# A change to a kernel

A Trainium2 kernel in raw Bass. Each change is traced through the code before it is run; then its result is given, and at the end why.

## The inputs

From the reference program:

~~~python
D_MODEL = 2048
BATCH = 1
SEQ = 256
DEPTH = 1
HY_WIDTH = D_MODEL // 2
HY_ORDER = 2
FILT_EMB = 33
FILT_BANDS = (FILT_EMB - 1) // 2
FILT_HIDDEN = 64
MIN_DECAY = math.log(1e-2) / 1.5
MAX_DECAY = math.log(1e-2) / 0.3
SG_CHUNK = 128
SG_GROUPS = 8
SG_WIDTH = D_MODEL // 2
SG_HEAD_DIM = SG_WIDTH // SG_GROUPS
N_HY_COLS = 3 * HY_WIDTH
N_SG_COLS = 2 * SG_WIDTH
N_GATE_COLS = 2 * D_MODEL
N_IN = N_HY_COLS + N_SG_COLS + N_GATE_COLS
N_EXPERT_GROUPS = 4
EXPERTS_PER_GROUP = 4
N_EXPERTS = N_EXPERT_GROUPS * EXPERTS_PER_GROUP
TOP_K_INNER = 2
D_EXPERT = D_MODEL // 4
EPS = 1e-6
kernel_name = 'hybrid_hyena_sgu_hmoe_encoder'
~~~

The reference program's inputs, by name, type and shape:

~~~text
x: float32 [1, 256, 2048]
g_mix: float32 [1, 2048]
w_in: float32 [1, 2048, 9216]
b_in: float32 [1, 9216]
conv_w: float32 [1, 3, 3072]
conv_b: float32 [1, 3072]
filt_w1: float32 [1, 33, 64]
filt_b1: float32 [1, 64]
filt_w2: float32 [1, 64, 64]
filt_b2: float32 [1, 64]
filt_w3: float32 [1, 64, 4096]
filt_freq: float32 [1, 64]
hy_skip: float32 [1, 2, 1024]
sg_ln_g: float32 [1, 1024]
sg_ln_b: float32 [1, 1024]
sg_w: float32 [1, 8, 128, 128]
sg_b: float32 [1, 8, 128]
w_hy_out: float32 [1, 1024, 2048]
w_sg_out: float32 [1, 1024, 2048]
w_out: float32 [1, 2048, 2048]
g_ffn: float32 [1, 2048]
w_rg: float32 [1, 2048, 4]
b_rg: float32 [1, 4]
w_re: float32 [1, 4, 2048, 4]
b_re: float32 [1, 4, 4]
w_gate: float32 [1, 16, 2048, 512]
w_up: float32 [1, 16, 2048, 512]
w_down: float32 [1, 16, 512, 2048]
g_final: float32 [2048]
~~~

## The kernel

This version passes the check below. Parts that the changes do not touch are left out, as marked.

~~~python
import math
from contextlib import ExitStack
import concourse.bass as bass
from concourse import mybir
F32 = mybir.dt.float32
F32R = mybir.dt.float32r
I32 = mybir.dt.int32
ACT = mybir.ActivationFunctionType
ALU = mybir.AluOpType
AX = mybir.AxisListType.X
P = 128
L = 256
TB = L // P
D = 2048
KD = D // P
W = D // 2
CT = W // P
N = 512
HALVES = W // N
C_U = 3 * W
C_GHY = 5 * W
C_GSG = 7 * W
EMB, HID = 33, 64
GROUPS, PER = 4, 4
FE = D // 4
CAP = 128
EPS = 1e-6
UK = 2
RAW, SPLIT = 8, 4
MAGIC = 1.5 * 2.0 ** 23
PI_HI = 6.28125
PI_LO = 2.0 * math.pi - PI_HI
GATHER_AT, GATHER_BANK = [81, 84, 87, 90], [3, 0, 1, 3]
GATE_AT = [0] + [16 + 24 * e for e in range(PER - 1)]
DOWN_AT = [32 + 24 * e for e in range(PER - 1)] + [88]
A8, B8, C8, D8, E8, M8 = 0, 4, 10, 16, 22, 26
def static_le(value, bound):
    return isinstance(value, int) and value <= bound
def build(nc, x, w_in, w_hy_out, w_sg_out, w_out, w_gate, w_up, w_down, b_in, filt_w3, hy_skip,
          ln_g, ln_b, g_ffn, g_final, b_router,
          g_mix_c, conv_w_c, conv_b_c, b_hy_c, filt_w1, filt_w2, filt_vec, sg_w_t, sg_b_t, w_router,
          zpos, decay, dft, idft, ident_in, before_in, ones_in, slots_in, rank_in, out):
    ctx = ExitStack()
    with ctx:
        def sb(name, shape, dt=F32):
            return ctx.enter_context(nc.sbuf_tensor(name, shape, dt))
        def sem(name):
            return ctx.enter_context(nc.semaphore(name))
# ... lines 49 to 63 left out
        ident = sb("ident", [P, P])
        before = sb("before", [P, P])
        ones = sb("ones", [P, P])
        slots = sb("slots", [P, CAP])
        rank = sb("rank", [P, TB, 4])
        bias = sb("bias", [P, 2, N])
        conv_w = sb("conv_w", [P, 3 * CT, 3])
        conv_b = sb("conv_b", [P, 3 * CT])
        b_hy = sb("b_hy", [P, 3 * CT])
        g_mix = sb("g_mix", [P, KD])
        fvec = sb("fvec", [P, 4])
        sgb = sb("sgb", [P, CT])
        wr = sb("wr", [P, KD, 20])
        brt = sb("brt", [P, TB, 20])
        stat = sb("stat", [P, 64])
        var = sb("var", [P, 4, TB])
        rstd = sb("rstd", [P, 4, TB])
        minus_half = sb("minus_half", [P, TB])
        (x_tok,), (prod_y, k_resp), (zt, zpad), (x2_tok,) = region(
            "region_x", TB * D,
            [("x_tok", [P, TB, D], F32)],
            [("prod_y", [P, 4, N], F32), ("k_resp", [P, 4, N], F32)],
            [("zt", [P, TB, N], F32), ("zpad", [P, 4, L + 2], F32)],
            [("x2_tok", [P, TB, D], F32)])
# ... lines 88 to 96 left out
        sil, prod, perm, perm_t, _, y_hi, y_lo, act_hi, act_lo = moe
        (dft_f, dft_i, dec, w3s, hp_skip), (lng, lnb, sgw), filt_mem, (gl_row,) = region(
# ... lines 99 to 102 left out
            [("filt_a", [P, L], F32), ("filt_b", [P, L], F32), ("filt_c", [P, L], F32), ("w1s", [EMB, HID], F32),
             ("w2s", [HID, P], F32), ("zp", [EMB, L], F32)],
            [("gl_row", [P, D], F32)])
        filt_a, filt_b, filt_c, w1s, w2s, zp = filt_mem
        vt = z_all[:, 0]
        a2 = sb("a2", [P, 2, L])
        sig = sb("sig", [P, TB, N])
        oh = sb("oh", [P, 12, TB, 4])
        posi = sb("posi", [P, 9, TB])
        comb = sb("comb", [P, TB, 4])
        combg = sb("combg", [P, 4])
        lesel = sb("lesel", [P, TB, 16])
        logits = sb("logits", [P, TB, 20])
        rounds = sb("rounds", [P, 1], I32)
# ... lines 117 to 122 stand in the diff
            "conv_done", "dve_order", "f_arg", "f_mm", "f_sin", "filt_in", "filt_mm", "ga_hi", "ga_lo", "ga_mm",
            "gelu_done", "gf_in", "gl_in", "h3_in_0", "h3_in_1", "h_ev_act", "h_ev_dve", "h_ready", "h_tr",
            "h_norm", "half_in", "hsd_ready", "inv_mm", "k_mm", "k_ready", "ln_done", "m_hi", "m_lo", "m_t", "merged_ready",
# ... lines 126 to 133 stand in the diff
                self.eng, self.s, self.base, self.k = eng, s, 0, 0
            def link(self, ins):
                ins.then_inc(self.s, 1)
                self.k += 1
                self.eng.wait_ge(self.s, self.base + self.k)
            def enter(self, base):
                self.base, self.k = base, 0
        feat_hi_k = feat_hi[:].rearrange("p (k t) -> p k t", k=KD)
        feat_lo_k = feat_lo[:].rearrange("p (k t) -> p k t", k=KD)
# ... lines 143 to 146 left out
        xg_hi = mid_hi[:].rearrange("p (k s) -> p k s", k=KD)
        xg_lo = mid_lo[:].rearrange("p (k s) -> p k s", k=KD)
        wide_t = wide[:].rearrange("p (b d) -> p b d", b=TB)
        vt_c = vt.rearrange("p (c t) -> p c t", c=CT)
        z_flat = z_all[:].rearrange("p r n -> p (r n)")
        def pair(c):
            return bank[:, 2 * (c % 2):2 * (c % 2) + 2, :]
        block = ctx.enter_context(nc.Block())
        @block.sync
        def _(sp):
            def load(idx8, u, src):
                n = 8 * idx8 + u - RAW + 1
                if not static_le(n, 0):
                    sp.wait_ge(lo_done, n)
                sp.dma_start(raw[:, u % RAW], src).then_inc(ld[u % RAW], 16)
# ... lines 162 to 169 stand in the diff
                if c >= 2:
                    sp.wait_ge(S["biased"], c - 1)
                bias_chunk(c % 2, C_U + c * N)
                for u in range(8):
                    load(A8 + c, u, win[u, :, :, C_U + c * N:C_U + (c + 1) * N])
# ... lines 175 to 177 left out
            with sp.Fori(2, 6) as c:
                for u in range(8):
                    load(B8 + c, u, win[u, :, :, bass.ds((c - 2) * N, N)])
            def gate_turns(p8, col, proj, biased):
                with sp.Fori(1, 3) as o:
                    for h in range(2):
                        sp.wait_ge(S["biased"], 2 * o + (biased + h - 3))
                        at = sp.snap((2 * o + h) * N)
# ... lines 186 to 192 left out
            sp.wait_ge(S["ot_ready"], 5)
            for b in range(TB):
                sp.dma_start(x2_tok[:, b], x[0, b * P:(b + 1) * P]).then_inc(S["x_again"], 16)
# ... lines 196 to 198 left out
            def expert(i8, pos, e, kinds):
                for kind in kinds:
                    if kind in "gu":
                        w = (w_gate if kind == "g" else w_up)[0]
                        for u in range(8):
                            src = w[bass.ds(e, 1), u * UK * P:(u + 1) * UK * P, :].rearrange(
# ... lines 205 to 207 left out
                    else:
                        for c in range(4):
                            for u in range(2):
                                src = w_down[0][bass.ds(e, 1), u * UK * P:(u + 1) * UK * P,
# ... lines 212 to 223 left out
            sp.wait_ge(S["route_ready"], 1)
# ... lines 225 to 228 left out
            for b in range(TB):
                sp.wait_ge(S["y_out"], b + 1)
                sp.dma_start(out[0, b * P:(b + 1) * P], wide_t[:, b]).then_inc(S["out_done"], 16)
            sp.wait_ge(S["out_done"], 16 * TB)
        @block.gpsimd
        def _(pool):
            pool.memset(minus_half[:], -0.5).then_inc(S["half_in"], 1)
            pool.wait_ge(S["half_in"], 1)
            for n in range(4):
                pool.wait_ge(S["var_ready"], n + 1)
                pool.tensor_tensor(rstd[:, n], var[:, n], minus_half[:], ALU.pow).then_inc(S["rstd_ready"], 1)
        @block.scalar
        def _(act):
            order = Order(act, S["act_order"])
            def split_hi(i8, u, nxt=None):
                act.wait_ge(ld[u % RAW], 16 * (i8 + u // RAW) + 16)
                n = 8 * i8 + u - SPLIT + 1
                if not static_le(n, 0):
                    act.wait_ge(unit_done, n)
                nc.scalar.activation(w_hi[:, u % SPLIT], raw[:, u % RAW], ACT.Copy).then_inc(hi_done, 1)
            def splits(i8, lo_, hi_, hooks={}):
                for u in range(lo_, hi_):
# ... lines 251 to 281 stand in the diff
                                     ACT.Gelu).then_inc(S["gelu_done"], 1)
# ... lines 283 to 293 stand in the diff
                    act.wait_ge(S["conv_done"], c)
                for j in range(4):
                    ins = nc.scalar.activation(zpad[:, j, 1:L + 1], bank[:, 4 + j // 2, (j % 2) * L:(j % 2 + 1) * L],
                                               ACT.Identity, bias=b_hy[:, bass.ds(4 * c + j, 1)])
                ins.then_inc(S["zpad_ready"], 1)
            def mix_evac_hi():
                act.wait_ge(S["ysg_t"], 1)
                for q in range(4):
                    nc.scalar.activation(mid_hi[:, q * N:(q + 1) * N], bank[:, 4 + q], ACT.Copy).then_inc(S["ysg_hi"], 1)
            def ln_load():
                act.wait_ge(S["a2_ready"], 1)
                act.dma_start(lng[:], ln_g.partition_broadcast(P)).then_inc(S["sg_in"], 16)
                act.dma_start(lnb[:], ln_b.partition_broadcast(P)).then_inc(S["sg_in"], 16)
                act.dma_start(sgw[:], sg_w_t).then_inc(S["sg_in"], 16)
            def table_load():
# ... lines 309 to 316 stand in the diff
                for p in range(2):
                    splits(B8 + 2 * h + p, 4, 12, {6: [lambda: z_bias(2 * h + p - 1)],
                                                   11: [lambda: z_evac(2 * h + p, p)]})
            z_bias(5)
            def h3_load(o, h):
                w3v = filt_w3[0].rearrange("h (d o n) -> d h o n", d=2, o=2)
                for d in range(2):
                    act.dma_start(w3s[d * HID:(d + 1) * HID, :],
# ... lines 325 to 328 left out
            def v_evac(o):
                for q in range(4):
                    act.wait_ge(S["v_t"], 4 * o + q + 1)
                    c, b = 4 * (q // 2), q % 2
                    nc.scalar.activation(v_tok[:, b, c * P:(c + 4) * P], bank[:, 4 + q], ACT.Copy
                                         ).then_inc(S["vtok_ready"], 1)
            def k_evac(s):
                act.wait_ge(S["k_mm"], s + 1)
                for q in range(2):
                    ins = nc.scalar.activation(k_resp[:, 2 * q:2 * q + 2], bank[:, 4 + 2 * q:6 + 2 * q], ACT.Copy)
                ins.then_inc(S["k_ready"], 1)
            def sigmoid(n):
                act.wait_ge(S["biased"], n + 5)
                nc.scalar.activation(sig[:], sig[:], ACT.Sigmoid).then_inc(S["sig_ready"], 1)
# ... lines 343 to 357 left out
            nc.scalar.activation(yhy_hi[:], vt, ACT.Copy).then_inc(S["yhy_hi_s"], 1)
            def m_evac(n, dst):
                act.wait_ge(S["m_t"], n + 1)
                for q in range(2):
                    ins = nc.scalar.activation(dst[:, q * N:(q + 1) * N], bank[:, 4 + q], ACT.Copy)
                ins.then_inc(S["m_hi"], 1)
# ... lines 364 to 368 left out
            act.wait_ge(S["yhy_lo_s"], 1)
            act.dma_start(gf_row[:], g_ffn.partition_broadcast(P)).then_inc(S["gf_in"], 16)
            act.wait_ge(S["h3_in_0"], 192)
            act.dma_start(gl_row[:], g_final.partition_broadcast(P)).then_inc(S["gl_in"], 16)
            m_evac(2, feat_hi[:, 2 * N:4 * N])
            def square(c):
                act.wait_ge(S["x_mid"], c + 1)
                for b in range(TB):
                    nc.scalar.activation(sig[:, b], x2_tok[:, b, c * N:(c + 1) * N], ACT.Square,
                                         accum_out=stat[:, 48 + 4 * b + c:49 + 4 * b + c]).then_inc(S["sumsq2"], 1)
            def h_evac(c):
                act.wait_ge(S["h_tr"], c + 1)
                nc.scalar.activation(h_t[:, 4 * c:4 * c + 2].rearrange("p k t -> p (k t)"), bank[:, 4],
                                     ACT.Copy).then_inc(S["h_ev_act"], 1)
# ... lines 383 to 387 left out
            square(3)
            h_evac(3)
            act.wait_ge(S["rstd_ready"], 3)
            act.wait_ge(S["h_tr"], 4)
# ... lines 392 to 397 stand in the diff
            nc.scalar.activation(oh[:, 1], oh[:, 0], ACT.Exp).then_inc(S["r_exp"], 1)
            act.wait_ge(S["r_m12"], 1)
            nc.scalar.activation(stat[:, 16:18], stat[:, 14:16], ACT.Exp).then_inc(S["r_exp2"], 1)
            def gather_evac(n, q, src):
                act.wait_ge(S["ga_mm"], 4 * n + q + 1)
# ... lines 403 to 413 stand in the diff
                    y_evac(q)
                def y_evac_here(q):
                    act.wait_ge(unit_done, 8 * i8 + (90 + 2 * q))
                    y_evac(q)
                def perm_evac():
                    act.wait_ge(S["perm_tr"], i + 1)
                    act.wait_ge(S["sc_mm"], 8 * i + 8)
                    nc.scalar.activation(perm_t[:], bank[:, 3, 0:L], ACT.Copy).then_inc(S["perm_t_s"], 1)
                def silu(e):
# ... lines 423 to 425 left out
                    else:
                        act.wait_ge(S["ga_lo"], 4 * i + 4)
                    nc.scalar.activation(sil[:], bank[:, 0], ACT.Silu).then_inc(S["silu_done"], 1)
                def act_split_hi(e):
# ... lines 430 to 432 left out
                    nc.scalar.activation(act_hi[:, e % 2], bank[:, 2], ACT.Copy).then_inc(S["act_hi_s"], 1)
# ... lines 434 to 449 left out
            y_evac(2)
            y_evac(3)
            act.wait_ge(S["moe_done"], 1)
            for b in range(TB):
                nc.scalar.activation(wide_t[:, b], x2_tok[:, b], ACT.Square,
                                     accum_out=stat[:, 20 + b:21 + b]).then_inc(S["sumsq3"], 1)
        @block.vector
        def _(dve):
# ... lines 458 to 460 left out
            def splits(i8, lo_, hi_, hooks={}):
                for u in range(lo_, hi_):
                    dve.wait_ge(hi_done, 8 * i8 + u + 1)
                    V.tensor_tensor(w_lo[:, u % SPLIT], raw[:, u % RAW], w_hi[:, u % SPLIT],
                                    ALU.subtract).then_inc(lo_done, 1)
                    for f in hooks.get(u, ()):
# ... lines 467 to 480 stand in the diff
                                     ALU.add, ALU.mult))
                link(V.tensor_scalar(filt_c[0:h], filt_b[0:h], 1.0 / (2.0 * math.pi), MAGIC, ALU.mult, ALU.add))
                link(V.tensor_scalar(filt_c[0:h], filt_c[0:h], MAGIC, None, ALU.subtract))
# ... lines 484 to 498 stand in the diff
                dve.wait_ge(S["gelu_done"], 4)
                for b in range(TB):
                    for s in range(2):
                        link(V.bn_stats(oh_flat[:, 6 * s:6 * s + 6], wide_t[:, b, W + s * N:W + (s + 1) * N]))
                    link(V.bn_aggr(stat[:, 8 + 2 * b:10 + 2 * b], oh_flat[:, 0:12]))
                V.tensor_scalar(var[:, 1], moments[:, :, 1], EPS, None, ALU.add).then_inc(S["var_ready"], 1)
            def layer_norm(b):
                dve.wait_ge(S["sg_in"], 48)
                dve.wait_ge(S["rstd_ready"], 2)
                v = wide_t[:, b, W:2 * W]
                link(V.tensor_scalar(v, v, moments[:, b, 0:1], rstd[:, 1, b:b + 1], ALU.subtract, ALU.mult))
                link(V.tensor_tensor(v, v, lng[:], ALU.mult))
                V.tensor_tensor(v, v, lnb[:], ALU.add).then_inc(S["ln_done"], 1)
            oh_flat = oh[:].rearrange("p a b c -> p (a b c)")
            def mix():
                dve.wait_ge(S["mix_done"], 1)
                for g in range(8):
                    V.scalar_tensor_tensor(wide_t[:, :, g * P:(g + 1) * P],
                                           bank[:, 4 + g // 2, (g % 2) * L:(g % 2 + 1) * L].rearrange(
                                               "p (b k) -> p b k", b=TB),
                                           sgb[:, g:g + 1], wide_t[:, :, g * P:(g + 1) * P],
                                           ALU.add, ALU.mult).then_inc(S["ysg"], 1)
            def mix_evac_lo():
                for q in range(4):
                    dve.wait_ge(S["ysg_hi"], q + 1)
                    V.tensor_tensor(mid_lo[:, q * N:(q + 1) * N], bank[:, 4 + q], mid_hi[:, q * N:(q + 1) * N],
                                    ALU.subtract).then_inc(S["ysg_lo"], 1)
            def conv(c):
                dve.wait_ge(S["zpad_ready"], c + 1)
                dst = z_flat[:, bass.ds(c * 4 * L, 4 * L)].rearrange("p (j t) -> p j t", j=4)
                w = conv_w[:, bass.ds(4 * c, 4), :]
                cb = conv_b[:, bass.ds(4 * c, 4)]
                for tap in range(3):
                    for j in range(4):
                        z = zpad[:, j, tap:tap + L]
                        if tap == 0:
                            ins = V.tensor_scalar(dst[:, j], z, w[:, j, 0:1], cb[:, j:j + 1], ALU.mult, ALU.add)
                        else:
                            ins = V.scalar_tensor_tensor(dst[:, j], z, w[:, j, tap:tap + 1], dst[:, j],
                                                         ALU.mult, ALU.add)
# ... lines 539 to 549 stand in the diff
                order.enter(k0 + 4 * (h - 1))
                for p in range(2):
                    splits(B8 + 2 * h + p, 4, 12, {6: [lambda: conv(2 * h + p - 1)]})
                assert order.k == 4
            order.enter(k0 + 8)
# ... lines 555 to 558 left out
            def h_evac(s, o, h):
                dve.wait_ge(S["filt_mm"], s + 1)
                dve.wait_ge(S[f"h3_in_{h}"], 64 * o + 64)
                link(V.tensor_tensor(prod_y[:, 0:2], bank[:, 4:6], dec[:], ALU.mult))
                link(V.tensor_tensor(prod_y[0:1, 0], prod_y[0:1, 0], hp_skip[:], ALU.add))
                V.tensor_tensor(prod_y[:, 2:4], bank[:, 6:8], dec[:], ALU.mult).then_inc(S["hsd_ready"], 1)
            def products(s):
                dve.wait_ge(S["u_mm"], s + 1)
# ... lines 567 to 569 left out
                link(V.tensor_tensor(prod_y[:, 0:2], uc, kc, ALU.mult))
                link(V.tensor_tensor(sig[:], us, ks, ALU.mult))
                link(V.tensor_tensor(prod_y[:, 0:2], prod_y[:, 0:2], sig[:], ALU.subtract))
                link(V.tensor_tensor(prod_y[:, 2:4], uc, ks, ALU.mult))
                link(V.tensor_tensor(sig[:], us, kc, ALU.mult))
                V.tensor_tensor(prod_y[:, 2:4], prod_y[:, 2:4], sig[:], ALU.add).then_inc(S["y_ready"], 1)
                dve.wait_ge(S["y_ready"], s + 1)
            def ot(s, o, h):
                dve.wait_ge(S["inv_mm"], s + 1)
                dst = z_flat[:, h * 4 * L:(h + 1) * 4 * L]
                src = bank[:, 4:6].rearrange("p b n -> p (b n)")
                V.tensor_tensor(dst, src, z_flat[:, bass.ds(o * CT * L + (CT + 4 * h) * L, 4 * L)],
                                ALU.mult).then_inc(S["ot_ready"], 1)
# ... lines 583 to 589 stand in the diff
                dst = wide_t[:, :, bass.ds(chunk * N, N)]
                if add:
                    link(V.tensor_tensor(sig[:], bank[:, 2:4], sig[:], ALU.mult))
                    V.tensor_tensor(dst, dst, sig[:], ALU.add).then_inc(S["merged_ready"], 1)
                else:
                    V.tensor_tensor(dst, bank[:, 2:4], sig[:], ALU.mult).then_inc(S["merged_ready"], 1)
            def gate_done(i8, u):
                dve.wait_ge(unit_done, 8 * i8 + u)
            def turn(i8, n0, t0, o, add, extra):
# ... lines 599 to 602 left out
                def p0():
                    gate_done(i8, 12)
                    merge(n0, 2 * o, add)
# ... lines 606 to 618 left out
            k0 = order.base + order.k
# ... lines 620 to 631 left out
            dve.wait_ge(S["yhy_hi_s"], 1)
            V.tensor_tensor(yhy_lo[:], vt, yhy_hi[:], ALU.subtract).then_inc(S["yhy_lo_s"], 1)
            def m_evac(n, hi, lo):
                dve.wait_ge(S["m_hi"], n + 1)
                for q in range(2):
                    ins = V.tensor_tensor(lo[:, q * N:(q + 1) * N], bank[:, 4 + q], hi[:, q * N:(q + 1) * N],
                                          ALU.subtract)
                ins.then_inc(S["m_lo"], 1)
# ... lines 640 to 643 left out
            def residual(c):
# ... lines 645 to 649 left out
                dst = x2_tok[:, :, cols]
                V.tensor_tensor(dst, bank[:, 2 * (c % 2):2 * (c % 2) + 2], dst, ALU.add).then_inc(S["x_mid"], 1)
                dve.wait_ge(S["x_mid"], c + 1)
                for b in range(TB):
                    ins = V.tensor_tensor(wide_t[:, b, cols], x2_tok[:, b, cols], gf_row[:, cols], ALU.mult)
# ... lines 655 to 672 left out
            for b in range(TB):
                ins = V.scalar_tensor_tensor(logits[:, b], bank[:, 6 + b, 0:20], rstd[:, 2, b:b + 1], brt[:, b],
# ... lines 675 to 688 left out
            def make_perm(i):
                pv = posi[:, bass.ds(i, 1), :].rearrange("p i b -> p (i b)")
                for b in range(TB):
                    ins = V.tensor_scalar(perm[:, b], slots[:], pv[:, b:b + 1], None, ALU.is_equal)
                ins.then_inc(S["perm_ready"], 1)
# ... lines 694 to 731 left out
            link(V.tensor_tensor(comb[:], comb[:], oh[:, 7], ALU.add))
            dve.sem_inc(S["route_ready"], 1)
            def gather_evac(n, q, src):
                dve.wait_ge(S["ga_hi"], 4 * n + q + 1)
                V.tensor_tensor(mid_lo[:, q * N:(q + 1) * N], bank[:, src], mid_hi[:, q * N:(q + 1) * N],
                                ALU.subtract).then_inc(S["ga_lo"], 1)
            def y_evac(n, q):
                dve.wait_ge(S["yg_hi"], 4 * n + q + 1)
                V.tensor_tensor(y_lo[:, q * N:(q + 1) * N], bank[:, 4 + q], y_hi[:, q * N:(q + 1) * N],
                                ALU.subtract).then_inc(S["yg_lo"], 1)
            def scatter_add(n, s, src):
                dve.wait_ge(S["sc_mm"], 8 * n + s + 1)
                dst = x2_tok[:, s % 2, (s // 2) * N:(s // 2 + 1) * N]
                V.tensor_tensor(dst, bank[:, src], dst, ALU.add).then_inc(S["sc_add"], 1)
            def combg_copy(n):
                dve.wait_ge(S["comb_mm"], n + 1)
# ... lines 748 to 758 stand in the diff
                    dve.wait_ge(unit_done, 8 * i8 + GATE_AT[e] + 16)
                    if e:
                        dve.wait_ge(S["act_t"], PER * i + e)
                    else:
                        dve.wait_ge(S["combg_s"], i + 1)
                    V.scalar_tensor_tensor(prod[:], bank[:, 1], combg[:, e:e + 1], sil[:],
                                           ALU.mult, ALU.mult).then_inc(S["prod_done"], 1)
                def act_split_lo(e):
                    dve.wait_ge(S["act_hi_s"], PER * i + e + 1)
                    V.tensor_tensor(act_lo[:, e % 2], bank[:, 2], act_hi[:, e % 2],
                                    ALU.subtract).then_inc(S["act_lo_s"], 1)
# ... lines 770 to 772 left out
                hooks = {1: [lambda: y_evac(i, 2)], 3: [lambda: y_evac(i, 3)], 60: [next_perm],
                         84: [lambda: combg_copy(i + 1)], 93: [lambda: y_evac(i + 1, 0)], 95: [lambda: y_evac(i + 1, 1)]}
# ... lines 775 to 800 left out
            dve.wait_ge(S["rstd_ready"], 4)
            for b in range(TB):
                V.scalar_tensor_tensor(wide_t[:, b], x2_tok[:, b], rstd[:, 3, b:b + 1], gl_row[:],
                                       ALU.mult, ALU.mult).then_inc(S["y_out"], 1)
        @block.tensor
        def _(pe):
            mm = nc.tensor.matmul
            def gemm(i8, u0, n, lhs, acc, hooks={}, rows=TB, start=True, stop=True, k0=0, kend=None):
                hi, lo = lhs
                for u in range(n):
                    pe.wait_ge(lo_done, 8 * i8 + u0 + u + 1)
                    s = (u0 + u) % SPLIT
                    for j in range(UK):
                        k = k0 + UK * u + j
                        first, last_k = start and u == 0 and j == 0, stop and u == n - 1 and j == UK - 1
                        for b in range(rows):
                            cols = slice(b * P, (b + 1) * P)
                            mm(acc[b], hi[:, k, cols], w_hi[:, s, j], start=first, stop=False)
                            mm(acc[b], hi[:, k, cols], w_lo[:, s, j], start=False, stop=False)
                            last = mm(acc[b], lo[:, k, cols], w_hi[:, s, j], start=False, stop=last_k)
                    last.then_inc(unit_done, 1)
                    for f in hooks.get(u0 + u, ()):
                        f()
                return last
            def acc(p):
                return [bank[:, 2 * p], bank[:, 2 * p + 1]]
# ... lines 827 to 852 stand in the diff
                pe.wait_ge(S["zpad_ready"], 1)
                pe.wait_ge(S["f_arg"], 2)
                for g in range(8):
                    last = mm(bank[:, 4 + g // 2, (g % 2) * L:(g % 2 + 1) * L].rearrange("p (b k) -> p b k", b=TB),
                              sgw[:, g], wide_t[:, :, W + g * P:W + (g + 1) * P], start=True, stop=True)
                last.then_inc(S["mix_done"], 1)
            def sgu_transpose():
                pe.wait_ge(S["ysg"], 8)
                for k in range(CT):
                    for b in range(TB):
                        last = nc.tensor.transpose(bank[:, 4 + k // 2, (k % 2) * L + b * P:(k % 2) * L + (b + 1) * P],
                                                   wide_t[:, b, k * P:(k + 1) * P], ident[:])
                last.then_inc(S["ysg_t"], 1)
            def z_transpose(c):
                pe.wait_ge(S["zt_ready"], c + 1)
                if isinstance(c, int) and c == 0:
                    pe.wait_ge(S["f_arg"], 2)
                else:
                    pe.wait_ge(S["zpad_ready"], c)
                    pe.wait_ge(S["ysg_lo"], 4)
                for j in range(4):
                    for b in range(TB):
                        last = nc.tensor.transpose(bank[:, 4 + j // 2, (j % 2) * L + b * P:(j % 2) * L + (b + 1) * P],
                                                   zt[:, b, j * P:(j + 1) * P], ident[:])
                last.then_inc(S["z_t"], 1)
            pe.wait_ge(S["biased"], 3)
            gemm(B8, 0, 8, feat, acc(0), {})
            pe.wait_ge(S["biased"], 4)
            gemm(B8 + 1, 0, 8, feat, acc(1), {1: [lambda: z_transpose(0)], 4: [sgu_mix]})
            sgu_transpose()
            with pe.Fori(1, 3) as h:
                for p in range(2):
                    pe.wait_ge(S["zt_ready"], 2 * h + p - 1)
                    gemm(B8 + 2 * h + p, 0, 8, feat, acc(p), {2: [lambda: z_transpose(2 * h + p - 1)]})
            z_transpose(5)
            def v_transpose(o):
                pe.wait_ge(S["ot_ready"], 2 * o + 1)
                for q in range(4):
                    c, b = 4 * (q // 2), q % 2
                    for j in range(4):
                        last = nc.tensor.transpose(bank[:, 4 + q, j * P:(j + 1) * P],
                                                   vt_c[:, c + j, b * P:(b + 1) * P], ident[:])
                    last.then_inc(S["v_t"], 1)
            def filt(s, o, h):
                pe.wait_ge(S["h3_in_%d" % h], 64 * o + 64)
                if h == 0:
                    pe.wait_ge(S["vtok_ready"], 4 * o + 4)
                else:
                    pe.wait_ge(S["ot_ready"], 2 * o + 2)
                for d in range(2):
                    for b in range(TB):
                        last = mm(bank[:, 4 + 2 * d + b], a2[:, d, b * P:(b + 1) * P], w3s[:], start=True, stop=True)
                last.then_inc(S["filt_mm"], 1)
            def transform(rhs_c, rhs_s):
                for f in range(4):
                    rhs = rhs_c if f < 2 else rhs_s
                    for b in range(TB):
                        last = mm(bank[:, 4 + f], dft_f[:, b, f * P:(f + 1) * P], rhs[b], start=b == 0, stop=b == TB - 1)
# ... lines 911 to 915 left out
            def spectrum(s, h):
                pe.wait_ge(S["k_ready"], s + 1)
                v = [v_tok[:, b, h * N:(h + 1) * N] for b in range(TB)]
                transform(v, v).then_inc(S["u_mm"], 1)
            def inverse(s):
                pe.wait_ge(S["y_ready"], s + 1)
                for j in range(4):
                    for f in range(4):
                        last = mm(bank[:, 4 + j // 2, (j % 2) * L:(j % 2 + 1) * L], prod_y[:, f, j * P:(j + 1) * P],
                                  dft_i[:, f], start=f == 0, stop=f == 3)
                last.then_inc(S["inv_mm"], 1)
            def turn(i8, n0, o, proj, hooks):
                pe.wait_ge(S["biased"], n0 + 4)
# ... lines 929 to 931 left out
                pe.wait_ge(S["biased"], n0 + 5)
# ... lines 933 to 935 left out
            pe.wait_ge(S["zt_ready"], 6)
            pe.wait_ge(S["ysg_lo"], 4)
# ... lines 938 to 948 left out
            def m_transpose(n, chunk):
                pe.wait_ge(S["yhy_lo_s"], 1)
                if not static_le(n, 0):
                    pe.wait_ge(S["m_lo"], n)
                for j in range(4):
                    for b in range(TB):
                        last = nc.tensor.transpose(bank[:, 4 + j // 2, (j % 2) * L + b * P:(j % 2) * L + (b + 1) * P],
                                                   wide_t[:, b, chunk * N + j * P:chunk * N + (j + 1) * P], ident[:])
                last.then_inc(S["m_t"], 1)
# ... lines 958 to 963 left out
            def h_transpose(c):
# ... lines 965 to 968 left out
                for j in range(4):
                    for b in range(TB):
                        k = 4 * c + j
                        last = nc.tensor.transpose(bank[:, 4 + j // 2, (j % 2) * L + b * P:(j % 2) * L + (b + 1) * P],
                                                   wide_t[:, b, k * P:(k + 1) * P], ident[:])
                last.then_inc(S["h_tr"], 1)
            def router(c):
                pe.wait_ge(S["h_ev_act"], c + 1)
                pe.wait_ge(S["h_ev_dve"], c + 1)
                for b in range(TB):
                    for k in range(4 * c, 4 * c + 4):
                        last = mm(bank[:, 6 + b, 0:20], h_t[:, k, b * P:(b + 1) * P], wr[:, k],
                                  start=k == 0, stop=k == KD - 1)
                return last
# ... lines 983 to 991 left out
            for c in range(4):
                if c >= 2:
                    pe.wait_ge(S["x_mid"], c - 1)
# ... lines 995 to 1002 left out
            router(3).then_inc(S["r_mm"], 1)
# ... lines 1004 to 1008 left out
            mm(bank[:, 2, 64:68], ones[:], oh[:, 2, 1], start=False, stop=True).then_inc(S["pos_mm"], 1)
            def gather(n, q, dst):
                for kk in range(4):
                    k = 4 * q + kk
                    for b in range(TB):
                        last = mm(bank[:, dst, kk * CAP:(kk + 1) * CAP], wide_t[:, b, k * P:(k + 1) * P], perm[:, b],
                                  start=b == 0, stop=b == TB - 1)
                last.then_inc(S["ga_mm"], 1)
            def comb_gather(n):
                pe.wait_ge(S["perm_ready"], n + 1)
                for b in range(TB):
                    last = mm(bank[:, 2, 0:4], perm[:, b], comb[:, b], start=b == 0, stop=b == TB - 1)
                last.then_inc(S["comb_mm"], 1)
# ... lines 1022 to 1032 left out
            def group(i8, i):
# ... lines 1034 to 1041 left out
                def act_transpose(e):
# ... lines 1043 to 1049 left out
                    for k in range(4):
                        last = nc.tensor.transpose(bank[:, 2, k * P:(k + 1) * P], prod[:, k * P:(k + 1) * P], ident[:])
# ... lines 1052 to 1065 left out
                def perm_transpose():
                    pe.wait_ge(S["sc_add"], 8 * i + 8)
                    for b in range(TB):
                        last = nc.tensor.transpose(bank[:, 3, b * P:(b + 1) * P], perm[:, b], ident[:])
# ... lines 1070 to 1130 left out
def kernel(**inputs):
# ... lines 1132 to 1141 left out
    laid.update(
        ln_g=a["sg_ln_g"], ln_b=a["sg_ln_b"], g_ffn=a["g_ffn"], g_final=a["g_final"][None],
        b_router=np.tile(np.concatenate([a["b_rg"][0], a["b_re"][0].reshape(-1)])[None], (1, TB)).reshape(1, TB, 20),
        g_mix_c=cols(a["g_mix"][0]),
        conv_w_c=np.stack([cols(a["conv_w"][0, j], vfirst) for j in range(3)], axis=-1),
        conv_b_c=cols(a["conv_b"][0], vfirst),
        b_hy_c=cols(a["b_in"][0, :3 * W], vfirst),
        filt_w1=a["filt_w1"],
        filt_w2=np.concatenate([a["filt_w2"][0]] * 2, axis=1),
        filt_vec=np.stack([np.tile(a["filt_freq"][0], 2), np.tile(a["filt_b1"][0], 2), np.tile(a["filt_b2"][0], 2),
                           np.repeat(np.array([1.0, -1.0], np.float32), HID)], axis=1),
        sg_w_t=a["sg_w"][0].transpose(2, 0, 1),
        sg_b_t=a["sg_b"][0].T,
        w_router=np.concatenate([a["w_rg"][0], a["w_re"][0].transpose(1, 0, 2).reshape(D, -1)], axis=1)
# ... lines 1156 to 1167 left out
~~~

## The check

Each version is built for the chip and then run in the instruction-level simulator with its race detector on. The run must end, and the outputs must be finite and agree with the reference within bounds. A version can fail by a data race, a semaphore race, a deadlock, NaN or inf, wrong values, a read of memory that it has not written, or a refusal by the build. The simulator fills memory that was never written with NaN and refuses most reads of bytes that still belong to an earlier tile.

## Change 1, to the kernel above

~~~diff
--- before.py
+++ after.py
@@ -117,6 +117,7 @@
         bank = ctx.enter_context(nc.psum_tensor("bank", [P, 8, N], F32))
         ld = [sem(f"weights_loaded_{i}") for i in range(RAW)]
         hi_done, lo_done, unit_done = sem("hi_done"), sem("lo_done"), sem("unit_done")
+        x_in = [sem(f"x_in_{c}") for c in range(D // N)]
         bias_in = [sem("bias_in_0"), sem("bias_in_1")]
         S = {n: sem(n) for n in (
             "a2_ready", "act_hi_s", "act_lo_s", "act_order", "act_t", "biased", "comb_mm", "combg_s", "consts_in",
@@ -126,8 +127,8 @@
             "mix_done", "moe_done", "oh_ready", "ot_ready", "out_done", "perm_ready", "perm_t_s",
             "perm_tr", "pos_mm", "prod_done", "r_exp", "r_exp2", "r_log", "r_m12", "r_mm", "route_ready",
             "rstd_ready", "sc_add", "sc_mm", "sg_in", "sig_ready", "silu_done", "sumsq", "sumsq2", "sumsq3",
-            "tables_in", "u_mm", "v_t", "var_ready", "vtok_ready", "x_again", "x_in", "x_mid", "xr", "xr_hi",
-            "xr_lo", "xr_t", "y_out", "y_ready", "yg_hi", "yg_lo", "yhy_hi_s", "yhy_lo_s", "ysg", "ysg_hi", "ysg_lo",
+            "ident_ready", "g_mix_in", "tables_in", "u_mm", "v_t", "var_ready", "vtok_ready", "x_again", "x_mid", "x_hi",
+            "x_lo", "x_t", "y_out", "y_ready", "yg_hi", "yg_lo", "yhy_hi_s", "yhy_lo_s", "ysg", "ysg_hi", "ysg_lo",
             "ysg_t", "z_t", "zpad_ready", "zt_ready")}
         class Order:
             def __init__(self, eng, s):
@@ -162,8 +163,9 @@
             def rows(w):
                 return w.rearrange("(u j p) n -> u p j n", j=UK, p=P)
             win, why, wsg, wo = rows(w_in[0]), rows(w_hy_out[0]), rows(w_sg_out[0]), rows(w_out[0])
-            for b in range(TB):
-                sp.dma_start(x_tok[:, b], x[0, b * P:(b + 1) * P]).then_inc(S["x_in"], 16)
+            for c in range(D // N):
+                sp.dma_start(x_tok[:, :, c * N:(c + 1) * N],
+                             x[0].rearrange("(b p) d -> p b d", p=P)[:, :, c * N:(c + 1) * N]).then_inc(x_in[c], 16)
             def bias_chunk(k, col):
                 sp.dma_start(bias[:, k], b_in[0:1, bass.ds(col, N)].partition_broadcast(P)).then_inc(bias_in[k], 16)
             for c in range(4):
@@ -251,31 +253,26 @@
                     split_hi(i8, u)
                     for f in hooks.get(u, ()):
                         f()
-            for dst, src in ((ident, ident_in), (g_mix, g_mix_c), (conv_w, conv_w_c), (conv_b, conv_b_c),
-                             (b_hy, b_hy_c), (fvec, filt_vec), (before, before_in), (ones, ones_in),
-                             (slots, slots_in), (rank, rank_in), (sgb, sg_b_t), (wr, w_router)):
-                act.dma_start(dst[:], src).then_inc(S["consts_in"], 16)
-            n_const = 12
-            act.dma_start(brt[:], b_router.partition_broadcast(P)).then_inc(S["consts_in"], 16)
-            n_const += 1
-            for dst, src in ((w1s, filt_w1[0]), (w2s, filt_w2), (zp, zpos)):
-                act.dma_start(dst[:], src).then_inc(S["filt_in"], 16)
-            act.wait_ge(S["x_in"], 16 * TB)
-            for b in range(TB):
-                nc.scalar.activation(wide_t[:, b], x_tok[:, b], ACT.Square,
-                                     accum_out=stat[:, b:b + 1]).then_inc(S["sumsq"], 1)
-            act.wait_ge(S["rstd_ready"], 1)
-            for b in range(TB):
-                nc.scalar.activation(wide_t[:, b], x_tok[:, b], ACT.Copy,
-                                     scale=rstd[:, 0, b:b + 1]).then_inc(S["xr"], 1)
-            act.wait_ge(S["consts_in"], 16 * n_const)
-            for q in range(KD // 2):
-                act.wait_ge(S["xr_t"], q + 1)
+            act.dma_start(ident[:], ident_in).then_inc(S["ident_ready"], 16)
+            act.dma_start(g_mix[:], g_mix_c).then_inc(S["g_mix_in"], 16)
+            def filter_load():
+                for dst, src in ((fvec, filt_vec), (w1s, filt_w1[0]), (w2s, filt_w2), (zp, zpos)):
+                    act.dma_start(dst[:], src).then_inc(S["filt_in"], 16)
+            def consts_load():
+                for dst, src in ((conv_w, conv_w_c), (conv_b, conv_b_c), (b_hy, b_hy_c), (sgb, sg_b_t),
+                                 (before, before_in), (ones, ones_in), (slots, slots_in), (rank, rank_in),
+                                 (wr, w_router), (brt, b_router.partition_broadcast(P))):
+                    act.dma_start(dst[:], src).then_inc(S["consts_in"], 16)
+            def x_evac(q):
+                act.wait_ge(S["x_t"], q + 1)
                 for j in range(2):
                     k = 2 * q + j
                     ins = nc.scalar.activation(feat_hi_k[:, k], bank[:, 4 + q % 4, j * L:(j + 1) * L], ACT.Copy,
                                                scale=g_mix[:, k:k + 1])
-                    ins.then_inc(S["xr_hi"], 1)
+                    ins.then_inc(S["x_hi"], 1)
+            def x_square(b):
+                nc.scalar.activation(wide_t[:, b], x_tok[:, b], ACT.Square,
+                                     accum_out=stat[:, b:b + 1]).then_inc(S["sumsq"], 1)
             def gelu(c):
                 act.wait_ge(S["biased"], c + 1)
                 nc.scalar.activation(wide_t[:, 0:2, bass.ds(c * N, N)], wide_t[:, 0:2, bass.ds(c * N, N)],
@@ -283,11 +280,11 @@
             def filter_sine(n, dst):
                 act.wait_ge(S["f_arg"], n)
                 nc.scalar.activation(dst, filt_c[0:HID if n == 1 else P], ACT.Sin).then_inc(S["f_sin"], 1)
-            filter_sine(1, filt_a[0:HID])
-            filter_sine(2, a2[:, 0])
             def z_evac(c, parity):
                 act.wait_ge(unit_done, 8 * (B8 + c) + 8)
-                nc.scalar.activation(zt[:], pair(parity), ACT.Copy).then_inc(S["zt_ready"], 1)
+                for b in range(TB):
+                    ins = nc.scalar.activation(zt[:, b], pair(parity)[:, b], ACT.Copy, scale=rstd[:, 0, b:b + 1])
+                ins.then_inc(S["zt_ready"], 1)
             def z_bias(c):
                 act.wait_ge(S["z_t"], c + 1)
                 if not static_le(c, 0):
@@ -309,8 +306,13 @@
                 act.wait_ge(S["mix_done"], 1)
                 act.dma_start(dft_f[:], dft).then_inc(S["tables_in"], 16)
                 act.dma_start(dft_i[:], idft).then_inc(S["tables_in"], 16)
+            act.wait_ge(S["g_mix_in"], 16)
+            x_evac(0)
             splits(A8, 0, 52, {
-                7: [ln_load], 12: [lambda: gelu(0)], 20: [lambda: gelu(1)], 28: [lambda: gelu(2)],
+                **{u: [lambda u=u: x_evac(u + 1)] for u in range(7)},
+                7: [filter_load, lambda: x_square(0)], 8: [lambda: x_square(1)], 9: [consts_load],
+                12: [lambda: gelu(0)], 14: [lambda: filter_sine(1, filt_a[0:HID])],
+                18: [lambda: filter_sine(2, a2[:, 0])], 22: [ln_load], 20: [lambda: gelu(1)], 28: [lambda: gelu(2)],
                 36: [lambda: gelu(3)], 43: [lambda: z_evac(0, 0)], 45: [lambda: z_bias(0)],
                 49: [table_load], 51: [lambda: z_evac(1, 1), mix_evac_hi]})
             with act.Fori(1, 3) as h:
@@ -392,6 +394,7 @@
             for b in range(TB):
                 nc.scalar.activation(wide_t[:, b], wide_t[:, b], ACT.Copy,
                                      scale=rstd[:, 2, b:b + 1]).then_inc(S["h_norm"], 1)
+            act.wait_ge(S["r_mm"], 1)
             nc.scalar.activation(perm_t[:, 0:P], ident[:], ACT.Copy, scale=0.0)
             nc.scalar.activation(perm_t[:, P:2 * P], ident[:], ACT.Copy, scale=0.0).then_inc(S["perm_t_s"], 1)
             act.wait_ge(S["r_log"], 1)
@@ -403,11 +406,11 @@
                 nc.scalar.activation(mid_hi[:, q * N:(q + 1) * N], bank[:, src], ACT.Copy).then_inc(S["ga_hi"], 1)
             def y_evac(q):
                 nc.scalar.activation(y_hi[:, q * N:(q + 1) * N], bank[:, 4 + q], ACT.Copy).then_inc(S["yg_hi"], 1)
+            for q in range(2):
+                nc.scalar.activation(y_hi[:, q * N:(q + 1) * N], x2_tok[:, 0, q * N:(q + 1) * N], ACT.Copy
+                                     ).then_inc(S["yg_hi"], 1)
             for q in range(4):
                 gather_evac(0, q, 4 + q)
-            act.wait_ge(S["ga_lo"], 4)
-            y_evac(0)
-            y_evac(1)
             def group(i8, i):
                 def y_evac_last(q):
                     act.wait_ge(unit_done, 8 * i8 + (2 * q - 6))
@@ -467,14 +470,15 @@
                         f()
             def mean_square(n, src):
                 V.tensor_scalar(var[:, n], src, 1.0 / D, EPS, ALU.mult, ALU.add).then_inc(S["var_ready"], 1)
-            dve.wait_ge(S["sumsq"], TB)
-            mean_square(0, stat[:, 0:2])
-            for q in range(KD // 2):
+            def x_evac(q):
+                dve.wait_ge(S["x_hi"], 2 * q + 2)
                 for j in range(2):
                     k = 2 * q + j
-                    dve.wait_ge(S["xr_hi"], 2 * q + 2)
                     V.scalar_tensor_tensor(feat_lo_k[:, k], bank[:, 4 + q % 4, j * L:(j + 1) * L], g_mix[:, k:k + 1],
-                                           feat_hi_k[:, k], ALU.mult, ALU.subtract).then_inc(S["xr_lo"], 1)
+                                           feat_hi_k[:, k], ALU.mult, ALU.subtract).then_inc(S["x_lo"], 1)
+            def x_norm():
+                dve.wait_ge(S["sumsq"], TB)
+                mean_square(0, stat[:, 0:2])
             def filter_arg(n, h, bcol):
                 dve.wait_ge(S["f_mm"], n)
                 link(V.tensor_scalar(filt_b[0:h], bank[0:h, 4, 0:L], fvec[0:h, bcol:bcol + 1], fvec[0:h, 0:1],
@@ -484,15 +488,16 @@
                 link(V.scalar_tensor_tensor(filt_b[0:h], filt_c[0:h], -PI_HI, filt_b[0:h], ALU.mult, ALU.add))
                 link(V.scalar_tensor_tensor(filt_b[0:h], filt_c[0:h], -PI_LO, filt_b[0:h], ALU.mult, ALU.add))
                 V.tensor_scalar(filt_c[0:h], filt_b[0:h], math.pi, -math.pi, ALU.min, ALU.max).then_inc(S["f_arg"], 1)
-            filter_arg(1, HID, 1)
-            filter_arg(2, P, 2)
-            dve.wait_ge(S["f_sin"], 2)
-            V.tensor_scalar(a2[:, 1], a2[:, 0], fvec[:, 3:4], None, ALU.mult).then_inc(S["a2_ready"], 1)
+            def filter_sign():
+                dve.wait_ge(S["f_sin"], 2)
+                V.tensor_scalar(a2[:, 1], a2[:, 0], fvec[:, 3:4], None, ALU.mult).then_inc(S["a2_ready"], 1)
             def sg_add(c, par):
                 dve.wait_ge(unit_done, 8 * (A8 + c) + 8)
                 dve.wait_ge(bias_in[par], 16 * (c // 2 + 1))
+                dve.wait_ge(S["rstd_ready"], 1)
                 for b in range(TB):
-                    ins = V.tensor_tensor(wide_t[:, b, c * N:(c + 1) * N], pair(par)[:, b], bias[:, par], ALU.add)
+                    ins = V.scalar_tensor_tensor(wide_t[:, b, c * N:(c + 1) * N], pair(par)[:, b],
+                                                 rstd[:, 0, b:b + 1], bias[:, par], ALU.mult, ALU.add)
                 ins.then_inc(S["biased"], 1)
             moments = stat[:, 8:12].rearrange("p (b m) -> p b m", m=2)
             def ln_moments():
@@ -539,11 +544,18 @@
                     if tap < 2:
                         link(ins)
                 ins.then_inc(S["conv_done"], 1)
-            link(V.memset(zpad[:, :, 0:1], 0.0))
-            link(V.memset(zpad[:, :, L + 1:L + 2], 0.0))
+            def pad_borders():
+                link(V.memset(zpad[:, :, 0:1], 0.0))
+                link(V.memset(zpad[:, :, L + 1:L + 2], 0.0))
             hooks = {8 * c + 11: [lambda c=c: sg_add(c, c % 2)] for c in range(4)}
-            hooks.update({37: [ln_moments], 39: [lambda: layer_norm(0)], 41: [lambda: layer_norm(1)],
+            hooks.update({32: [pad_borders], 37: [ln_moments], 39: [lambda: layer_norm(0)], 41: [lambda: layer_norm(1)],
                           45: [lambda: conv(0)], 47: [mix], 51: [mix_evac_lo]})
+            hooks.update({u: [lambda u=u: x_evac(u + 1)] for u in range(7)})
+            hooks[9] = [x_norm]
+            hooks[14] = [lambda: filter_arg(1, HID, 1)]
+            hooks[18] = [lambda: filter_arg(2, P, 2)]
+            hooks[20] = [filter_sign]
+            x_evac(0)
             splits(A8, 0, 52, hooks)
             k0 = order.base + order.k
             with dve.Fori(1, 3) as h:
@@ -583,7 +595,8 @@
             def gate_add(n, par, turn):
                 dve.wait_ge(bias_in[par], 16 * (turn + 3))
                 for b in range(TB):
-                    ins = V.tensor_tensor(sig[:, b], bank[:, b], bias[:, par], ALU.add)
+                    ins = V.scalar_tensor_tensor(sig[:, b], bank[:, b], rstd[:, 0, b:b + 1], bias[:, par],
+                                                 ALU.mult, ALU.add)
                 ins.then_inc(S["biased"], 1)
             def merge(n, chunk, add):
                 dve.wait_ge(S["sig_ready"], n + 1)
@@ -748,11 +761,12 @@
                 if not static_le(n, 0):
                     dve.wait_ge(S["prod_done"], PER * n)
                 V.tensor_copy(combg[:], bank[:, 2, 0:4]).then_inc(S["combg_s"], 1)
+            dve.wait_ge(S["r_mm"], 1)
+            for q in range(2):
+                V.tensor_copy(y_lo[:, q * N:(q + 1) * N], x2_tok[:, 0, q * N:(q + 1) * N]).then_inc(S["yg_lo"], 1)
             for q in range(4):
                 gather_evac(0, q, 4 + q)
             combg_copy(0)
-            y_evac(0, 0)
-            y_evac(0, 1)
             def group(i8, i):
                 def product(e):
                     dve.wait_ge(S["silu_done"], PER * i + e + 1)
@@ -827,26 +841,33 @@
             feat = (feat_hi_k, feat_lo_k)
             mid = (mid_hi_k, mid_lo_k)
             yhy = (yhy_hi_k, yhy_lo_k)
-            n_const = 13
-            pe.wait_ge(S["consts_in"], 16 * n_const)
-            pe.wait_ge(S["xr"], TB)
-            for q in range(KD // 2):
+            def x_transpose(q):
+                if q % 2 == 0:
+                    pe.wait_ge(x_in[q // 2], 16)
                 if q >= 4:
-                    pe.wait_ge(S["xr_lo"], 2 * (q - 4) + 2)
+                    pe.wait_ge(S["x_lo"], 2 * (q - 4) + 2)
                 for j in range(2):
                     for b in range(TB):
                         k = 2 * q + j
                         last = nc.tensor.transpose(bank[:, 4 + q % 4, j * L + b * P:j * L + (b + 1) * P],
-                                                   wide_t[:, b, k * P:(k + 1) * P], ident[:])
-                last.then_inc(S["xr_t"], 1)
-            pe.wait_ge(S["xr_lo"], KD)
-            pe.wait_ge(S["filt_in"], 48)
-            mm(bank[0:HID, 4, 0:L], w1s[:], zp[:], start=True, stop=True).then_inc(S["f_mm"], 1)
-            pe.wait_ge(S["f_sin"], 1)
-            mm(bank[:, 4, 0:L], w2s[:], filt_a[0:HID], start=True, stop=True).then_inc(S["f_mm"], 1)
-            for c in range(4):
-                if c >= 2:
-                    pe.wait_ge(S["biased"], c - 1)
+                                                   x_tok[:, b, k * P:(k + 1) * P], ident[:])
+                last.then_inc(S["x_t"], 1)
+            def filter_first():
+                pe.wait_ge(S["filt_in"], 64)
+                mm(bank[0:HID, 4, 0:L], w1s[:], zp[:], start=True, stop=True).then_inc(S["f_mm"], 1)
+            def filter_second():
+                pe.wait_ge(S["f_sin"], 1)
+                mm(bank[:, 4, 0:L], w2s[:], filt_a[0:HID], start=True, stop=True).then_inc(S["f_mm"], 1)
+            pe.wait_ge(S["ident_ready"], 16)
+            for q in range(4):
+                x_transpose(q)
+            for u in range(8):
+                pe.wait_ge(S["x_lo"], 2 * u + 2)
+                gemm(A8, u, 1, feat, acc(0), {u: [lambda: x_transpose(u + 4)] if u < 4 else []},
+                     start=u == 0, stop=u == 7, k0=UK * u)
+            gemm(A8 + 1, 0, 8, feat, acc(1), {2: [filter_first], 6: [filter_second]})
+            for c in range(2, 4):
+                pe.wait_ge(S["biased"], c - 1)
                 gemm(A8 + c, 0, 8, feat, acc(c % 2))
             def sgu_mix():
                 pe.wait_ge(S["ln_done"], TB)
~~~

### Trace

1. Hunks in order.
 - Semaphores: array `x_in` of 4; `ident_ready`, `g_mix_in`, `x_hi`, `x_lo`, `x_t` added; `xr*` and the single `x_in` dropped.
 - SP: x loads by column chunk into `x_tok`.
 - ACT head: constants split into `ident`, `g_mix`, `filter_load` (4 DMAs on `filt_in`) and `consts_load` (10 DMAs on `consts_in`); x evacuation and squares become hooks; `z_evac` scales by `rstd`.
 - ACT router and MoE: wait on `r_mm`; `y_hi` seeded from `x2_tok`.
 - DVE: `x_evac`, `x_norm`, filter arguments and `pad_borders` become hooks; `sg_add` and `gate_add` scale by `rstd`; `y_lo` seeded.
 - PE: transposes read `x_tok`; filter matmuls sit inside the second gemm; the `consts_in` wait is gone.

2. x pipeline. `x_transpose(q)` waits `x_in[q // 2]` at 16 for even q. A chunk has 512 columns, which is k = 4c..4c+3, so q = 2c and 2c+1. That matches, and each semaphore carries one DMA. For q = 4 the slot bank 4 is reused after `x_lo` >= 2, the increments of `x_evac(0)`. For q = 7 the wait is 8, which covers `x_evac(3)`. The waits close it.

3. Can the interleaving deadlock? PE unit 0 waits `x_lo` 2 and `lo_done` 1. ACT does `x_evac(0)`, then split 0, then `x_evac(1)`; DVE does likewise. PE transposes 0..3 come first, so `x_t` reaches 4. Transpose 4 follows unit 0 and needs `x_lo` 2. ACT split 4 needs `unit_done` 1 and its hook `x_evac(5)` needs `x_t` 6, after unit 1, which needs `lo_done` 2 and `x_lo` 4, both available. At u = 6, `x_evac(7)` needs transpose 7, after unit 3 with `x_lo` 8. All inputs come earlier, so no cycle appears.

4. Accumulation. The gemm is called with n = 1, `start=u == 0`, `stop=u == 7`, `k0=UK * u`. Start holds only at u = 0, j = 0; stop only at u = 7, j = 1. k runs 0..15. The transposes use banks 4 to 7 and the accumulators 0 and 1, so no zero region is cleared between the parts.

5. Filter chain. `filter_first` follows unit 10 and waits `filt_in` 64, four DMAs of 16, including `fvec`. Bank 4 is free, because unit 7 waited `x_lo` 16. DVE hook 14 waits `f_mm` 1, so its `fvec` read is ordered through PE. ACT hook 14 waits `f_arg` 1; `filter_second`, after unit 14, waits `f_sin` 1. ACT split 18 needs `unit_done` 15, which unit 14 gives before that wait. Hooks 18 and 20 follow in order, and `ln_load` at 22 waits `a2_ready`, so the overlaid `filt_mem` bytes are finished with.

6. rstd. `x_square` comes after `x_evac(7)` on ACT, hence after all four x DMAs. `sumsq` goes to `x_norm` at DVE hook 9, then Pool, then `rstd_ready`. `sg_add(0)` at hook 11 waits `rstd_ready` 1. ACT's `z_evac` reads `rstd` after `gelu`, which waited `biased`, itself after that wait. Ordered. A per-row factor commutes with the matmul, and bias is added after it, so the values agree. The new `scalar_tensor_tensor` operands have one PSUM tensor, a [P,1] scalar and an SBUF tensor, which is legal: the Trainium skill's PSUM page allows VectorE at most one PSUM tensor input.

7. Overlays. `pad_borders` at DVE hook 32 writes `zpad`, sharing bytes with `x_tok`. DVE has by then seen `sumsq` 2 and `x_hi` 16, which follow every transpose and square. Closed.

8. Removed waits. The old code had `act.wait_ge(S["consts_in"], 16 * n_const)` and `pe.wait_ge(S["consts_in"], 16 * n_const)`. Both are deleted, and so is `n_const`. The new `consts_load` still increments `consts_in` ten times by 16. Which line waits on it? `ident`, `g_mix` and `fvec` have their own semaphores. The other ten are `conv_w`, `conv_b`, `b_hy`, `sgb`, `before`, `ones`, `slots`, `rank`, `wr`, `brt`. No printed line of the new version waits on `consts_in`.

9. Could another edge order the first reader? It is `z_bias(0)` at ACT hook 45: it waits `z_t` 1 (the `conv_done` wait is skipped or for c = 0 adds nothing), then runs `ACT.Identity, bias=b_hy[:, bass.ds(4 * c + j, 1)]`. The body is wholly visible, through the diff and the printed remainder.
 - Same-queue issue is not enough. The DMA page of the Trainium skill says that the ordering available is the completion semaphore, and that only the full increment means the data has landed.
 - ACT before hook 45: splits wait `ld` and `unit_done`; hooks wait `x_t`, `biased`, `f_arg`, `a2_ready`. None comes from these DMAs.
 - PE before `z_t`: `gemm`, its hooks, `x_transpose` and `z_transpose` wait `ident_ready`, `x_in`, `lo_done`, `x_lo`, `filt_in`, `f_sin`, `biased`, `zt_ready`, `f_arg`.
 - DVE: `hi_done`, `x_hi`, `sumsq`, `f_mm`, `f_sin`, `unit_done`, `bias_in`, `rstd_ready`, `gelu_done`, `sg_in` and its own `dve_order`. A separate DMA such as `sg_in`, issued later, proves nothing about earlier ones.
 - SP lines 175 to 177 and DVE lines 458 to 460 are left out. A DVE wait at its start would block `x_evac(0)`, while `consts_load` needs ACT past split 9, so such a wait could not stand there.

10. Other readers have no wait on `consts_in` either: `conv(0)` waits `zpad_ready` and reads `conv_w` and `conv_b`; `mix` waits `mix_done` and reads `sgb`; the router's `wr` follows later. In time the small loads probably land dozens of units earlier, so values would likely be right, yet nothing orders them.

11. MoE seeds. `y_hi` and `y_lo` get finite `x2_tok` data, and the zeroed `perm_t` multiplies it. `yg_hi` and `yg_lo` counts remain two each, and `r_mm` now precedes the overlaid writes on both engines. The users of the counts are partly left out.

12. Weighing. The pipeline, counts and arithmetic hold. What does not is step 9: the DMA write of `b_hy` against ACT's bias read, with no wait on `consts_in`; it is met on every schedule by a detector that follows semaphores. `conv_w` and `sgb` come after. A data race on `b_hy` is the forecast; the remaining doubt is a wait in an unseen line.

Verdict before the run: it fails with a data race (chance of passing: 8 in 100).

### Result

The version failed with a data race.

~~~text
PsumBankConflict: PSUM bank conflict (core 0): Activation READ(bank) and the earlier DVE READ(bank) both use PSUM bank 6, partitions 0-31, and nothing orders them: the earlier instruction is DVE instruction #489 and engine Activation is only synchronized with DVE instructions through #472.
Prior Instruction I-5441 : DVE TensorTensor wait:S[ga_hi]>=3 out=[dt.float32r@mid_lo_set+1024:[[2048, 128], [1, 512]]] in=[dt.float32@bank_set+3072:[[4096, 128], [1, 512]], dt.float32r@mid_hi_set+1024:[[2048, 128], [1, 512]]] op=AluOpType.subtract  update:S[ga_lo]++1
Current Instruction I-2979 : ACT Activation wait:S[unit_done]>=R[Activation_tmp_2974] out=[dt.float32r@y_hi_set+1024:[[2048, 128], [1, 512]]] in=[dt.float32@bank_set+3072:[[4096, 128], [1, 512]], 0, 1, 0] func=ActivationFunctionType.Copy  update:S[yg_hi]++1
~~~

## Trying a fix

The message sets ACT's read of bank 6, unordered, against the earlier DVE read by `gather_evac(0, 2, 6)`. The ACT instruction writes `y_hi` at offset 1024, so it is `y_evac(2)` after a `unit_done` wait. The DVE one waits `ga_hi` 3 and gives `ga_lo` 3, but ACT knows DVE only through #472, while that read is #489. The change replaced ACT's first two bank evacuations by copies from `x2_tok` and dropped `act.wait_ge(S["ga_lo"], 4)` with them. That wait had also covered `y_evac(2)` and `y_evac(3)`, which still read banks 6 and 7. A repair must put all four DVE gather reads before ACT's next PSUM evacuation. One wait after the gather loop does so for both banks and keeps the seeding.

~~~diff
--- before.py
+++ after.py
@@ -412,4 +412,5 @@
             for q in range(4):
                 gather_evac(0, q, 4 + q)
+            act.wait_ge(S["ga_lo"], 4)
             def group(i8, i):
                 def y_evac_last(q):
~~~

`ga_lo` 4 is the fourth DVE gather subtraction, so banks 4 to 7 are free of DVE reads before ACT enters the group. DVE needs only the four `ga_hi` increments, issued before this wait, so no cycle arises. Later `ga_lo` increments need later `ga_hi` ones from ACT, so the count is safe. The remaining risk is a second fault behind the first: the constants without their own wait, or left-out users of the seeded tiles. A pass is likely. Chance of passing: 83 in 100.

The patched version passed the check.

The pass confirms that the restored `ga_lo` wait cures the fault; the patched version was not run on a chip. "A repair must put all four DVE gather reads" first overstates it: `y_evac(2)` needs count 3, and `y_evac(3)` count 4. The seeding stays. Given up is ACT's freedom to enter the group during those subtractions; `y_evac_last` could hold the wait at `4 * i + 4` instead; the lines that call it are left out.

## Why change 1 failed

The Trainium skill's PSUM page decides this: ScalarE and VectorE may not access one bank and quadrant at the same time, reads included. Before the change, ACT's wait on `ga_lo` ordered the pair; `unit_done` vouches only for DVE work that PE itself had waited for. On a chip overlapping reads raise `PSUM_COLLISION` and mostly return wrong data, which could spoil `mid_lo`; whether they overlap in time was not run.

The trace in hindsight. The verdict was right, but by a wrong cause: step 9 blamed the `b_hy` DMA, and the fault was a PSUM bank conflict.

Step 8 lists the removed `consts_in` waits but omits `act.wait_ge(S["ga_lo"], 4)`, removed in the MoE hunk. Step 11 passes over that hunk without asking which bank `y_evac(2)` reads.

Step 12 is false where it says "met on every schedule by a detector that follows semaphores": the patched version adds no wait on `consts_in` and passes. Step 9's "proves nothing about earlier ones" is too strong as well. A DMA's semaphore increment lands only after every earlier write from that SDMA engine, and DVE waits for `sg_in` 48 in `layer_norm(0)`, before the split that PE needs for `unit_done` 42, which ACT's split 45 awaits. Whether that order, or a wait in an unseen line, is what covered the constants stays unsettled, and so does the "nothing orders them" of step 10.

To carry over. When a change removes a wait on another engine, list every later access that the wait had ordered, not only the ones removed with it. In PSUM, two engines' accesses to one bank and quadrant need an order even where both are reads. A wait on a third engine's count supplies it only where that engine had itself waited, directly or through another, for the earlier access.
